# A change to a kernel

A Trainium2 kernel in raw Bass. Each change is traced through the code before it is run; then its result is given, and at the end why.

## The inputs

From the reference program:

~~~python
D_MODEL = 1024
BATCH = 1
SEQ = 256
DEPTH = 1
ATTN_HEADS = 8
HEAD_DIM = D_MODEL // 16
ATTN_WIDTH = ATTN_HEADS * HEAD_DIM
ROPE_DIM = HEAD_DIM // 4
ROPE_THETA = 500000.0
MOBA_BLOCK = 256
MOBA_TOP_K = 3
QUERY_CHUNK = 64
POOL_WINDOWS = (2, 4, 8, 16)
POOL_GROUPS = len(POOL_WINDOWS)
POOL_WIDTH = D_MODEL // 2
POOL_GROUP_DIM = POOL_WIDTH // POOL_GROUPS
N_BRANCHES = 2
IN_WIDTH = 3 * ATTN_WIDTH + POOL_WIDTH + N_BRANCHES * D_MODEL
D_FF = 2816
CONV_WIDTH = 3
EPS = 1e-6
NEG_INF = -1e30
DEPTH_2 = 2
MLA_HEADS = 8
MLA_NOPE = 64
MLA_ROPE = 32
MLA_V = 64
Q_LORA = 384
KV_LORA = 256
ROPE_BASE = 10000.0
DSA_HEADS = 8
DSA_DIM = 64
IDX_HEADS = 8
IDX_DIM = 32
TOPK_MAX = 256
D_MIX = MLA_HEADS * MLA_V + DSA_HEADS * DSA_DIM
N_EXPERTS = 16
N_GROUPS = 4
EXPERTS_PER_GROUP = N_EXPERTS // N_GROUPS
TOP_K_EXPERTS = 2
GROUP_SCORE_K = 2
D_FF_EXPERT = 512
ALPHA = (2.0 * DEPTH_2) ** 0.25
BETA = (8.0 * DEPTH_2) ** -0.25
Q_BLOCK = 128
LN_EPS = 1e-5
RMS_EPS = 1e-6
def setup_inputs(seed=0):
    out = dict(first_inputs(seed))
    for name, value in second_inputs(seed + 1).items():
        if name != "x":
            out[name + "_2"] = value
    return out
def setup_inputs(seed=0):
    import zlib
    import numpy as np
    out = dict(_drawn_inputs(seed))
    spreads = {}
    factors = {'norm_mix_g': 3.395,
     'q_norm_g': 8.0,
     'k_norm_g': 8.0,
     'norm_ffn_g': 2.992,
     'conv_b': 3.099,
     'q_norm_g_2': 8.0,
     'kv_norm_g_2': 8.0,
     'router_bias_2': 4.12}
    for name, (base, spread) in spreads.items():
        noise = np.random.default_rng([zlib.crc32(name.encode()), seed]).standard_normal(out[name].shape)
        drawn = base * np.exp(spread * noise) if base else spread * noise
        out[name] = __import__('jax').numpy.asarray(drawn.astype(out[name].dtype))
    for name, factor in factors.items():
        out[name] = (out[name] * factor).astype(out[name].dtype)
    return out
~~~

## The kernel

This version passes the check below. Parts that the changes do not touch are left out, as marked.

~~~python
from contextlib import ExitStack
import numpy as np
import concourse.bass as bass
from concourse import mybir
F32 = mybir.dt.float32
F32R = mybir.dt.float32r
BF16 = mybir.dt.bfloat16
ACT = mybir.ActivationFunctionType
ALU = mybir.AluOpType
AX = mybir.AxisListType
P = 128
SEQ, D = 256, 1024
# ... lines 13 to 55 left out
S_FFN = 24
S_FFN_LOOP = S_FFN + 2
N_FF = FFC // 2
S_BLOCK2 = S_FFN + 3 * N_FF
L_IN, L_IN_B, L_IN_C, L_QUP, L_UK, L_UV, L_O, L_MOE = 0, 4, 6, 7, 9, 10, 11, 15
PER_EXPERT = 6
PER_ROUND = PER_EXPERT * EXPERTS
PER_LAYER = L_MOE + PER_ROUND
S_SECOND = S_BLOCK2 + PER_LAYER
S_END = S_BLOCK2 + LAYERS * PER_LAYER
def in_wide_ring(n):
    return n >= S_BLOCK2 and (n - S_BLOCK2) % PER_LAYER >= L_O
def slot_of(n):
    if in_wide_ring(n):
        return ((n - S_BLOCK2) % PER_LAYER - L_MOE) % (2 * RING)
    return n % RING
def last_in_slot(n):
    first = n - (n - S_BLOCK2) % PER_LAYER + L_O
# ... lines 74 to 104 left out
SEMAPHORES = """x_in first_in params_in ln_in out_stored
# ... lines 106 to 120 left out
 router_w_hi router_w_lo router_parts parts_copied router_logits router_exp router_step routed counted places_step rounds_known rows_hi rows_lo""".split()
SEMAPHORES += [f"{name}_{layer}" for layer in range(LAYERS) for name in """
 one_hot places_moved gathered xg_hi xg_lo gate_low gate_added silu_done up_low up_added act_gated
 act_turned act_hi act_lo dispatched dispatch_copied expert_out""".split()]
# ... lines 125 to 165 left out
def build(nc, A, out):
    ctx = ExitStack()
    with ctx:
        def sb(name, shape, dt=F32):
            return ctx.enter_context(nc.sbuf_tensor(name, shape, dt))
        S = {name: ctx.enter_context(nc.semaphore(name)) for name in SEMAPHORES}
# ... lines 172 to 182 left out
        raw = sb("raw", [P, RING, SLAB])
# ... lines 184 to 212 left out
        before = const[:, C_BEFORE:C_BEFORE + P]
# ... lines 214 to 254 left out
        def layer_base(layer):
            return S_BLOCK2 + layer * PER_LAYER
# ... lines 257 to 305 left out
        def _(sp):
# ... lines 307 to 311 left out
                    sem, local = ring("lo_done", n)
# ... lines 313 to 347 left out
            load(S_BLOCK2 - 1, down_steps[N_FF - 1])
            for layer in range(LAYERS):
                b = layer_base(layer)
                w = A["w_in_2"][layer]
                for i in range(4):
                    load(b + L_IN + i, rows_of(w, 2 * i, 2, 0, D))
# ... lines 354 to 428 left out
        def _(act):
            w = Waits(act, S)
            split = [0]
# ... lines 432 to 437 left out
            def splits_to(n):
                while split[0] <= min(n, S_END - 1):
                    m = split[0]
                    short = (m - S_BLOCK2) % PER_LAYER if m >= S_BLOCK2 else -1
                    size = {L_IN_C: DC * (IN2 - D - 512), L_UK: 1024, L_UV: 1024}.get(short, SLAB)
                    size = 3 * 4 * MLA_D if short in (L_QUP, L_QUP + 1) else size
                    split_hi(m, size=size)
                    split[0] += 1
# ... lines 446 to 509 left out
                    if after:
                        after(i)
                units[0] += 2 * HEADS
            def save_half(n, name, saves):
                wait_slab(act, "slab_used", n)
                for dst, src in saves:
                    nc.scalar.copy(dst, src).then_inc(S[name], 1)
            params()
            act.wait_ge(S["x_in"], 16 * HALVES)
            squares([x[:, i, :] for i in range(HALVES)], lambda i: xn[:, i, :])
            w.next("turned_params")
            nc.scalar.copy(vec[:], bank[0][:, 0:V_N]).then_inc(S["params_copied"], 1)
            w.next("params_copied")
            feature_major(DC, lambda c: V_G1 + c)
            w.next("turned_params")
            nc.scalar.copy(conv[:].rearrange("p t c -> p (t c)"), bank[1][:, 0:(TAPS + 1) * 2 * FFC])\
                .then_inc(S["params_copied"], 1)
            splits_to(S_QK + 5)
            save_half(S_QK + 3, "qk_saved0", [(qk[:, 0, 512 * i:512 * (i + 1)], bank[i][:]) for i in range(2)])
            splits_to(S_VU + 5)
            save_half(S_VU + 3, "vu_saved0", [(vu[:, 0, 512 * i:512 * (i + 1)], bank[4 + i][:]) for i in range(2)])
            for i in range(8):
                splits_to(S_GATE + i + 2)
                act.wait_ge(S["slab_used"], S_GATE + i + 1)
                for c in range(2):
                    nc.scalar.activation(gates[:, 2 * i + c, :], bank[i % 4][:, c * SEQ:(c + 1) * SEQ], ACT.Sigmoid,
                                         bias=vec[:, V_BG + 2 * i + c:V_BG + 2 * i + c + 1])\
                        .then_inc(S["gates_saved"], 1)
            w.next("pooled_summed")
            for i in range(2):
                nc.scalar.copy(pooled[:, 2 * i:2 * i + 2, :],
                               bank[4 + i][:].rearrange("p (g t) -> p g t", g=2)).then_inc(S["pooled_copied"], 1)
            w.next("mixed_summed")
            for g in range(GROUPS):
                nc.scalar.activation(xs[:, 4 + g, 0:SEQ], bank[6 + g // 2][:, (g % 2) * SEQ:(g % 2 + 1) * SEQ],
                                     ACT.Copy, scale=vec[:, V_PS + g:V_PS + g + 1]).then_inc(S["mixed_hi"], 1)
            act.wait_ge(S["fills_set"], 3)
            for b in range(4):
                w.next("pairs_turned")
                src = bank[b % 2][:].rearrange("p (c t) -> p c t", c=2)
                if b < 2:
                    nc.scalar.copy(q_t[:, 2 * b:2 * b + 2, :], src).then_inc(S["pairs_copied"], 1)
                else:
                    for odd in range(2):
                        part = slice(HD * odd, HD * (odd + 1))
                        first = 4 * (b - 2) + odd
                        nc.scalar.copy(k_t[part, first:first + 3:2, :], src[part]).then_inc(S["pairs_copied"], 1)
            splits_to(S_BA + 2)
            attention()
            feature_major(4)
            splits_to(S_OUT + 1)
            for i in range(4):
                w.next("ab_summed")
                nc.scalar.copy(xs[:, 2 * i:2 * i + 2, 0:SEQ], mix[:, 2 * i:2 * i + 2, :]).then_inc(S["mixed_hi"], 1)
            splits_to(S_OUT + 3)
            w.next("x_updated", 4)
            squares([x[:, i, :] for i in range(HALVES)], lambda i: xn[:, i, :])
            splits_to(S_FFN)
            feature_major(DC, lambda c: V_G2 + c)
            def ffn_step(n, par, j, jj=None):
                first = jj is None
                split_hi(n + 1, jj, 6)
                split_hi(n + 2, jj, 6)
                for side, name in ((0, "tap2_g"), (1, "tap2_v")):
                    if side and not first:
                        split_hi(n + 3, jj, 6)
                    act.wait_ge(S["slab_used"], count(n + side + 1, jj, 6))
                    if not first:
                        act.wait_ge(S["act_lo"], j)
                    for c in range(2):
                        at = j * 2 + side * FFC + c
                        nc.scalar.activation(y[:, side, c, :], bank[side][:, c * SEQ:(c + 1) * SEQ], ACT.Identity,
                                             bias=conv[:, TAPS, bass.ds(at, 1)],
                                             scale=conv[:, 2, bass.ds(at, 1)]).then_inc(S[name], 1)
                act.wait_ge(S["taps_g"], j * 2 + 2)
                nc.scalar.activation(y[:, 0, :, :], y[:, 0, :, :], ACT.Silu).then_inc(S["silu_done"], 1)
                act.wait_ge(S["act_ready"], j + 1)
                nc.scalar.copy(act_s[:, par, :, 0:SEQ], y[:, 1, :, :]).then_inc(S["act_hi"], 1)
            ffn_step(S_FFN, 0, 0)
            with act.Fori(0, (N_FF - 1) // 2) as jj:
# ... lines 590 to 595 stand in the diff
                splits_to(b + L_IN + 5)
                save_half(b + L_IN + 3, "in_saved0",
                          [(proj[:, 0, 512 * i:512 * (i + 1)], bank[i][:]) for i in range(2)])
                splits_to(b + L_IN_C + 1)
                save_half(b + L_IN_B + 1, "in_saved0", [(proj[:, 0, D:D + 512], bank[4][:])])
                w.next("in_saved0", 3)
                parts = [(i, at, n) for at, n in ((0, Q_LORA), (AT_KVA, KV_LORA)) for i in range(HALVES)]
                squares([proj[:, i, at:at + n] for i, at, n in parts],
                        lambda k: xn[:, parts[k][0], parts[k][1]:parts[k][1] + parts[k][2]],
                        after=lambda k: w.next("in_saved1", 5) if k == 1 else None)
                feature_major(QC + KVC, lambda c: V_QA + QC * layer + c if c < QC else V_KVA + KVC * layer + c - QC)
                splits_to(b + L_UV)
                w.next("pads_zero", 2)
                for i in range(2):
                    save_half(b + L_QUP + i, "qup_saved0",
                              [(q_up[:, 0, 4 * i:4 * i + 4, 0:MLA_D],
                                bank[2 * i][:, 0:4 * MLA_D].rearrange("p (h d) -> p h d", h=4))])
                save_half(b + L_UK, "uk_saved0",
                          [(k_up[:, 0, :, 0:HD], bank[4][:].rearrange("p (h d) -> p h d", h=HEADS))])
                save_half(b + L_UV, "uv_saved0", [(value[:, 0, :], bank[6][:])])
                for i in range(3):
                    w.next("turned_b")
                    nc.scalar.copy(sparse_t[:, 4 * i:4 * i + 2, :],
                                   bank[6][:].rearrange("p (c t) -> p c t", c=2)).then_inc(S["copied_even"], 1)
                    w.skip("turned_b")
                n_idx = HALVES * IDX_HEADS
                for i in range(n_idx):
                    keys = P * (i // IDX_HEADS + 1)
                    w.next("idx_scores")
                    w.upto("idx_added", n_idx * layer + i - 1)
                    nc.scalar.activation(logit[:, i % 2, 0:keys], bank[i % 2][:, 0:keys], ACT.Relu,
                                         scale=IDX_D ** -0.5).then_inc(S["idx_relu"], 1)
                for i in range(4):
                    w.next("turned_a")
                    nc.scalar.copy(q_t[:, 2 * i:2 * i + 2, :], bank[6][:].rearrange("p (c t) -> p c t", c=2))\
                        .then_inc(S["copied_q"], 1)
                    w.skip("turned_a")
                attention()
                nc.scalar.copy(router_s[:, :, 0:EXPERTS], router_w[:]).then_inc(S["router_w_hi"], 1)
                attention(after=lambda i: splits_to(b + L_O + L_O_AFTER.index(i)) if i in L_O_AFTER else None)
                feature_major(DC)
                splits_to(b + L_O + 3)
                splits_to(b + L_MOE)
                centred_squares()
                feature_major(DC)
                splits_to(b + L_MOE + RING - 1)
                w.next("router_parts")
                nc.scalar.copy(logit_parts, bank[0][0:2 * EXPERTS, 0:SEQ]).then_inc(S["parts_copied"], 1)
                w.next("router_logits")
                nc.scalar.activation(route[:, 0, :], bank[1][:, 0:HALVES * EXPERTS], ACT.Exp, scale=-1.0)\
                    .then_inc(S["router_exp"], 1)
                nc.scalar.copy(x_rows[:, 0], x[:]).then_inc(S["rows_hi"], 1)
                base = b + L_MOE
                V = Visits(act, layer)
                def low_rows(dst, src, name):
                    nc.scalar.copy(dst, src[SLOTS:2 * SLOTS, :]).then_inc(V.sem(name), 1)
                def turned_hi(v, j):
                    V.upto("act_turned", v, j)
                    nc.scalar.copy(act_t[:, :, 0:SLOTS], bank[2][:, 0:4 * SLOTS].rearrange("p (c s) -> p c s", c=4))\
                        .then_inc(V.sem("act_hi"), 1)
                def out_copied(last_slab, j):
                    wait_slab(act, "slab_used", last_slab, j, GROUP_SLABS)
                    for i in range(2):
                        nc.scalar.copy(expert_out[:, i, :], bank[2 + i][:]).then_inc(V.sem("expert_out"), 1)
                def start(j):
                    pass
                def group(g, j, first):
                    if not first:
                        out_copied(base - 3, j)
                    for n in range(base, base if j is None else base + 3 if first else base + 1):
                        split_hi(n, j, GROUP_SLABS)
                    for f in range(4):
                        V.groups("gathered", j, f + 1, 4)
                        nc.scalar.copy(xg[:, :, 2 * f:2 * f + 2, 0:SLOTS],
                                       bank[f % 2][:].rearrange("p (c e s) -> p e c s", c=2, e=EPG))\
                            .then_inc(V.sem("xg_hi"), 1)
                    for i in range(EPG):
                        n = base + first_slab(i, first)
                        after = n + (4 if first and i == 0 else 6)
                        split_hi(n + 3, j, GROUP_SLABS)
                        wait_slab(act, "slab_used", n + 1, j, GROUP_SLABS)
                        V.upto("gate_added", i - 1, j)
                        low_rows(low_g, bank[0], "gate_low")
                        if after == n + 6:
                            split_hi(n + 4, j, GROUP_SLABS)
                        V.upto("gate_added", i, j)
                        nc.scalar.activation(hg, hg, ACT.Silu).then_inc(V.sem("silu_done"), 1)
                        if after == n + 6:
                            turned_hi(i - 1, j)
                        V.upto("dispatched", i, j)
                        nc.scalar.copy(slot_to_token[:, i % 2, :], bank[3][:, 0:SEQ])\
                            .then_inc(V.sem("dispatch_copied"), 1)
                        nc.scalar.copy(slot_gate[:, i % 2:i % 2 + 1], bank[3][:, bass.ds(g * EPG + (SEQ + i), 1)])\
                            .then_inc(V.sem("dispatch_copied"), 1)
                        if after == n + 6:
                            split_hi(n + 5, j, GROUP_SLABS)
                        split_hi(after, j, GROUP_SLABS)
                        wait_slab(act, "slab_used", n + 3, j, GROUP_SLABS)
                        low_rows(low_u, bank[1], "up_low")
                        split_hi(after + 1, j, GROUP_SLABS)
                        if i < EPG - 1:
                            if after == n + 6:
                                out_copied(n + 5, j)
                            split_hi(after + 2, j, GROUP_SLABS)
                def finish(j, j0):
                    out_copied(base + PER_ROUND - 3, j0)
# ... lines 702 to 707 stand in the diff
        def _(dve):
            w = Waits(dve, S)
            split = [0]
            tt = nc.vector.tensor_tensor
            def split_lo(n, j=None, per=0, size=SLAB):
                wait_slab(dve, "hi_done", n, j, per)
                tt(lo[:, n % RING, 0:size], raw_slots[slot_of(n)][:, 0:size], hi[:, n % RING, 0:size].bitcast(F32),
                   ALU.subtract).then_inc(ring("lo_done", n)[0], 1)
            def splits_to(n):
                while split[0] <= min(n, S_END - 1):
                    m = split[0]
                    short = (m - S_BLOCK2) % PER_LAYER if m >= S_BLOCK2 else -1
                    size = {L_IN_C: DC * (IN2 - D - 512), L_UK: 1024, L_UV: 1024}.get(short, SLAB)
                    size = 3 * 4 * MLA_D if short in (L_QUP, L_QUP + 1) else size
                    split_lo(m, size=size)
                    split[0] += 1
            def mean_square(parts, eps, signals):
                if signals:
                    w.next("squares_summed", signals)
                for i, (at, k, n) in enumerate(parts):
                    ins = nc.vector.tensor_scalar(stat[:, 1, at:at + k], stat[:, 0, at:at + k], 1.0 / n, eps,
                                                  ALU.mult, ALU.add)
                    if i == len(parts) - 1:
                        ins.then_inc(S["mean_square"], 1)
            fm = [0]
            def feature_major(chunks, gain=None):
                for b in range(0, chunks, 2):
                    k = min(2, chunks - b)
                    w.next("fm_hi", 1 if gain is None else k)
                    src = bank[6 + fm[0] % 2][:, 0:k * SEQ].rearrange("p (c t) -> p c t", c=k)
                    if gain is None:
                        tt(xs[:, b:b + k, SEQ:2 * SEQ], src, xs[:, b:b + k, 0:SEQ].bitcast(F32), ALU.subtract)\
                            .then_inc(S["fm_lo"], 1)
                    else:
                        for c in range(k):
                            ins = nc.vector.scalar_tensor_tensor(
                                out=xs[:, b + c, SEQ:2 * SEQ], in0=src[:, c, :],
                                scalar=vec[:, gain(b + c):gain(b + c) + 1],
                                in1=xs[:, b + c, 0:SEQ].bitcast(F32), op0=ALU.mult, op1=ALU.subtract)
                        ins.then_inc(S["fm_lo"], 1)
                    fm[0] += 1
            def rotate(x1, x2, c, s, tmp, shape, step="rope"):
                c, s = (t.unsqueeze(2).broadcast_to(shape) for t in (c, s))
                for dst, a, t in ((0, x1, c), (1, x2, s), (2, x2, c), (3, x1, s)):
                    tt(tmp(dst), a, t, ALU.mult).then_inc(S["rope_products"], 1)
                w.next("rope_products", 4)
                tt(x1, tmp(0), tmp(1), ALU.subtract).then_inc(S["rope_summed"], 1)
                tt(x2, tmp(2), tmp(3), ALU.add).then_inc(S["rope_summed"], 1)
            units = [0]
            def attention(scale, col, sparse=False, before=None, after=None):
                base = units[0]
                def logits(i):
                    half, h = divmod(i, HEADS)
                    keys = P * (half + 1)
                    m = mask[:, half, 0:keys]
                    if sparse:
                        w.upto("logits", base + i - 1)
                        nc.vector.scalar_tensor_tensor(out=prob_bias(i, keys), in0=dist[:, half, 0:keys],
                                                       scalar=SLOPES[h] / scale, in1=sel_score[:, half, 0:keys],
                                                       op0=ALU.mult, op1=ALU.add).then_inc(S["bias_ready"], 1)
                        w.next("bias_ready")
                        m = prob_bias(i, keys)
                    dve.wait_ge(S["scores"], base + i + 1)
                    w.upto("probs", base + i - 1)
                    nc.vector.tensor_tensor_reduce(logit[:, i % 2, 0:keys], bank[i % 2][:, 0:keys], m, -scale, 3e38,
                                                   ALU.add, ALU.min, row_min[:, i:i + 1]).then_inc(S["logits"], 1)
                def save(half):
                    at = slice(HEADS * half, HEADS * (half + 1))
                    dve.wait_ge(S["probs"], base + HEADS * (half + 1))
                    nc.vector.reciprocal(row_inv[:, at], row_sum[:, at]).then_inc(S["sums_inverted"], 1)
                    w.next("sums_inverted")
                    dve.wait_ge(S["weighted"], base + HEADS * (half + 1))
                    tt(xn[:, half, col:col + WIDTH].rearrange("p (h d) -> p h d", h=HEADS),
                       bank[4 + half][:].rearrange("p (h d) -> p h d", h=HEADS),
                       row_inv[:, at].unsqueeze(2).broadcast_to([P, HEADS, HD]), ALU.mult)\
                        .then_inc(S["heads_saved"], 1)
                for i in range(2 * HEADS):
                    if before:
                        before(i)
                    logits(i)
                    if after:
# ... lines 789 to 943 left out
            splits_to(S_QK + 5)
# ... lines 945 to 951 left out
            splits_to(S_VU + 2)
# ... lines 953 to 956 left out
            splits_to(S_VU + 5)
            save_half(S_VU + 3, "vu_saved1", [(vu[:, 1, 512 * i:512 * (i + 1)], bank[6 + i][:]) for i in range(2)])
            splits_to(S_GATE + 2)
# ... lines 960 to 962 left out
            splits_to(S_GATE + 3)
# ... lines 964 to 968 left out
            splits_to(S_GATE + 4)
            w.next("qk_gained", 2)
            four = qk.rearrange("p a (h d) -> p a h d", d=HD)
            shape = [P, HALVES, 2 * HEADS, ROPE1]
            def tmp1(i):
                n = HALVES * 2 * HEADS * ROPE1
                flat = xn[:].rearrange("p a n -> p (a n)")[:, i * n:(i + 1) * n]
                return flat.rearrange("p (a h d) -> p a h d", a=HALVES, d=ROPE1)
            rotate(four[:, :, :, 0:ROPE1], four[:, :, :, ROPE1:2 * ROPE1], cos1, sin1, tmp1, shape)
            splits_to(S_GATE + 9)
            w.next("mixed_hi", GROUPS)
            for g in range(GROUPS):
                nc.vector.scalar_tensor_tensor(
                    out=xs[:, 4 + g, SEQ:2 * SEQ], in0=bank[6 + g // 2][:, (g % 2) * SEQ:(g % 2 + 1) * SEQ],
                    scalar=vec[:, V_PS + g:V_PS + g + 1], in1=xs[:, 4 + g, 0:SEQ].bitcast(F32),
                    op0=ALU.mult, op1=ALU.subtract).then_inc(S["mixed_lo"], 1)
            splits_to(S_BA + 2)
            attention(SC1, 0)
            feature_major(4)
            splits_to(S_BP + 1)
            dve.wait_ge(S["gates_saved"], 2 * 8)
            for i in range(4):
                dve.wait_ge(S["slab_used"], S_BA + i // 2 + 1)
                tt(mix[:, 2 * i:2 * i + 2, :], bank[i][:].rearrange("p (c t) -> p c t", c=2),
                   gates[:, 2 * i:2 * i + 2, :], ALU.mult).then_inc(S["a_gated"], 1)
            for i in range(4):
                if i % 2 == 0:
                    splits_to(S_OUT + i // 2)
                dve.wait_ge(S["slab_used"], S_BP + i // 2 + 1)
                part = gates[:, DC + 2 * i:DC + 2 * i + 2, :]
                tt(part, bank[4 + i][:].rearrange("p (c t) -> p c t", c=2), part, ALU.mult)\
                    .then_inc(S["b_gated"], 1)
            w.next("a_gated", 4)
            w.next("b_gated", 4)
            for i in range(4):
                part = mix[:, 2 * i:2 * i + 2, :]
                tt(part, part, gates[:, DC + 2 * i:DC + 2 * i + 2, :], ALU.add).then_inc(S["ab_summed"], 1)
            for i in range(4):
                w.next("mixed_hi")
                tt(xs[:, 2 * i:2 * i + 2, SEQ:2 * SEQ], mix[:, 2 * i:2 * i + 2, :],
                   xs[:, 2 * i:2 * i + 2, 0:SEQ].bitcast(F32), ALU.subtract).then_inc(S["mixed_lo"], 1)
            splits_to(S_OUT + 3)
            def add_to_x(first):
                for i in range(4):
                    part = x[:, i // 2, 512 * (i % 2):512 * (i % 2 + 1)]
                    tt(part, part, bank[first + i][:], ALU.add).then_inc(S["x_updated"], 1)
                w.next("x_updated", 4)
            dve.wait_ge(S["slab_used"], S_OUT + 4)
            add_to_x(0)
            mean_square([(0, HALVES, D)], EPS_RMS, HALVES)
            w.next("rstd_ready")
            for i in range(HALVES):
                nc.vector.tensor_scalar(xn[:, i, :], x[:, i, :], stat[:, 2, i:i + 1], None, ALU.mult)\
                    .then_inc(S["normed"], 1)
            splits_to(S_FFN)
            feature_major(DC, lambda c: V_G2 + c)
            def ffn_step(n, par, j, jj=None):
                first = jj is None
                split_lo(n + 1, jj, 6)
                split_lo(n + 2, jj, 6)
                for side, name in ((0, "g"), (1, "v")):
                    if side and not first:
                        split_lo(n + 3, jj, 6)
                    dve.wait_ge(S["tap2_" + name], j * 2 + 2)
                    for t, done in ((1, "tap1_"), (0, "taps_")):
                        back = 2 - t
                        if t == 0:
                            dve.wait_ge(S["tap1_" + name], j * 2 + 2)
                        for c in range(2):
                            dst = y[:, side, c, back:SEQ]
                            nc.vector.scalar_tensor_tensor(
                                out=dst, in0=bank[side][:, c * SEQ:(c + 1) * SEQ - back],
                                scalar=conv[:, t, bass.ds(j * 2 + side * FFC + c, 1)], in1=dst,
                                op0=ALU.mult, op1=ALU.add).then_inc(S[done + name], 1)
                dve.wait_ge(S["silu_done"], j + 1)
                dve.wait_ge(S["taps_v"], j * 2 + 2)
                tt(y[:, 1, :, :], y[:, 0, :, :], y[:, 1, :, :], ALU.mult).then_inc(S["act_ready"], 1)
                dve.wait_ge(S["act_hi"], j + 1)
                tt(act_s[:, par, :, SEQ:2 * SEQ], y[:, 1, :, :], act_s[:, par, :, 0:SEQ].bitcast(F32), ALU.subtract)\
                    .then_inc(S["act_lo"], 1)
            ffn_step(S_FFN, 0, 0)
            with dve.Fori(0, (N_FF - 1) // 2) as jj:
# ... lines 1051 to 1056 stand in the diff
                b = layer_base(layer)
                feature_major(DC)
                splits_to(b + L_IN + 5)
                save_half(b + L_IN + 3, "in_saved1", [(proj[:, 1, 512 * i:512 * (i + 1)], bank[2 + i][:]) for i in range(2)])
                splits_to(b + L_IN_C + 1)
                save_half(b + L_IN_C, "in_saved1", [(proj[:, 1, D:D + 512], bank[5][:])])
                for i in range(HALVES):
                    nc.vector.tensor_copy(proj[:, i, D + 512:IN2], bank[6 + i][:, 0:IN2 - D - 512])\
                        .then_inc(S["in_saved1"], 1)
                w.next("in_saved1", 5)
                w.next("in_saved0", 3)
                mean_square([(0, 2, Q_LORA), (2, 2, KV_LORA)], EPS_RMS, 2 * HALVES)
                kr = proj[:, :, AT_KR:AT_KR + KR]
                spare4 = spare.rearrange("p (i n) -> p i n", i=4)
                def tmp_k(i):
                    return spare4[:, i, 0:HALVES * ROPE2].rearrange("p (a h d) -> p a h d", a=HALVES, h=1)
                kr4 = kr.unsqueeze(2)
                rotate(kr4[:, :, :, 0:ROPE2], kr4[:, :, :, ROPE2:KR], cos2, sin2, tmp_k, [P, HALVES, 1, ROPE2])
                nc.vector.tensor_scalar(idx_w[:], proj[:, :, AT_IW:IN2], IDX_HEADS ** -0.5, None, ALU.mult)\
                    .then_inc(S["idx_weights"], 1)
                w.next("rstd_ready")
                for p_, (at, n) in enumerate(((0, Q_LORA), (AT_KVA, KV_LORA))):
                    for i in range(HALVES):
                        nc.vector.tensor_scalar(xn[:, i, at:at + n], proj[:, i, at:at + n],
                                                stat[:, 2, 2 * p_ + i:2 * p_ + i + 1], None, ALU.mult)\
                            .then_inc(S["normed"], 1)
                feature_major(QC + KVC, lambda c: V_QA + QC * layer + c if c < QC else V_KVA + KVC * layer + c - QC)
                splits_to(b + L_UV)
                w.next("pads_zero", 2)
                w.next("rope_summed", 2 if layer else 4)
                nc.vector.tensor_copy(k_up[:, :, :, HD:MLA_D], kr.unsqueeze(2).broadcast_to([P, HALVES, HEADS, KR]))\
                    .then_inc(S["kr_spread"], 1)
                for i in range(2):
                    save_half(b + L_QUP + i, "qup_saved1",
                              [(q_up[:, 1, 4 * i:4 * i + 4, 0:MLA_D],
                                bank[2 * i + 1][:, 0:4 * MLA_D].rearrange("p (h d) -> p h d", h=4))])
                w.next("qup_saved0", 2)
                w.next("qup_saved1", 2)
                save_half(b + L_UK, "uk_saved1",
                          [(k_up[:, 1, :, 0:HD], bank[5][:].rearrange("p (h d) -> p h d", h=HEADS))])
                save_half(b + L_UV, "uv_saved1", [(value[:, 1, :], bank[7][:])])
                def tmp_q(i):
                    return spare4[:, i, :].rearrange("p (a h d) -> p a h d", a=HALVES, h=HEADS)
                rotate(q_up[:, :, :, HD:HD + ROPE2], q_up[:, :, :, HD + ROPE2:MLA_D], cos2, sin2, tmp_q,
                       [P, HALVES, HEADS, ROPE2])
                w.skip("rope_summed", 2)
                for i in range(3):
                    w.next("turned_b", 2)
                    nc.vector.tensor_copy(sparse_t[:, 4 * i + 2:4 * i + 4, :], bank[7][:].rearrange("p (c t) -> p c t", c=2))\
                        .then_inc(S["copied_odd"], 1)
                w.next("idx_weights")
                score = sel_score
                for i in range(HALVES * IDX_HEADS):
                    half, h = divmod(i, IDX_HEADS)
                    keys = P * (half + 1)
                    dst = score[:, half, 0:keys]
                    w.next("idx_relu")
                    weight = idx_w[:, half, h:h + 1]
                    if h == 0:
                        nc.vector.tensor_scalar(dst, logit[:, i % 2, 0:keys], weight, None, ALU.mult)\
                            .then_inc(S["idx_added"], 1)
                    else:
                        nc.vector.scalar_tensor_tensor(out=dst, in0=logit[:, i % 2, 0:keys], scalar=weight, in1=dst,
                                                       op0=ALU.mult, op1=ALU.add).then_inc(S["idx_added"], 1)
                    w.next("idx_added")
                for half in range(HALVES):
                    keys = P * (half + 1)
                    dst = score[:, half, 0:keys]
                    tt(dst, dst, mask[:, half, 0:keys], ALU.add).then_inc(S["idx_masked"], 1)
                for i in range(4):
                    w.next("turned_a", 2)
                    nc.vector.tensor_copy(k_t[:, 2 * i:2 * i + 2, :], bank[7][:].rearrange("p (c t) -> p c t", c=2))\
                        .then_inc(S["copied_k"], 1)
                w.next("idx_masked", HALVES)
                assert KEEP // 8 == HEADS
                def largest(i):
                    half = i // HEADS
                    if i:
                        w.next("topk_step")
                    nc.vector.max(best, score[:, half, 0:P * (half + 1)]).then_inc(S["topk_step"], 1)
                def take(i):
                    dst = score[:, i // HEADS, 0:P * (i // HEADS + 1)]
                    w.next("topk_step")
                    nc.vector.match_replace(dst, best, dst, TAKEN).then_inc(S["topk_step"], 1)
                attention(SC_MLA, 0, before=largest, after=take)
                w.next("topk_step")
                for half in range(HALVES):
                    keys = P * (half + 1)
                    dst = score[:, half, 0:keys]
                    nc.vector.tensor_scalar(dst, dst, TAKEN * 0.5, -NEG, ALU.is_le, ALU.mult).then_inc(S["sel_step"], 1)
                w.next("sel_step", HALVES)
                for half in range(HALVES):
                    keys = P * (half + 1)
                    dst = score[:, half, 0:keys]
                    nc.vector.scalar_tensor_tensor(out=dst, in0=dst, scalar=NEG, in1=mask[:, half, 0:keys],
                                                   op0=ALU.add, op1=ALU.add).then_inc(S["sel_step"], 1)
                w.next("sel_step", HALVES)
                w.next("router_w_hi")
                tt(router_s[:, :, EXPERTS:2 * EXPERTS], router_w[:], router_s[:, :, 0:EXPERTS].bitcast(F32),
                   ALU.subtract).then_inc(S["router_w_lo"], 1)
                attention(SC_DSA, WIDTH, sparse=True,
                          after=lambda i: splits_to(b + L_O + L_O_AFTER.index(i)) if i in L_O_AFTER else None)
                feature_major(DC)
                splits_to(b + L_O + 3)
                wait_slab(dve, "slab_used", b + L_O + 3)
                for norm in range(2):
                    if norm:
                        feature_major(DC)
                        splits_to(b + L_MOE + 1)
                        router()
                        splits_to(b + L_MOE + 2)
                        w.next("rows_hi")
# ... lines 1169 to 1174 stand in the diff
                        nc.vector.scalar_tensor_tensor(out=part, in0=part, scalar=ALPHA,
                                                       in1=bank[4 * norm + i][:], op0=ALU.mult, op1=ALU.add,
                                                       accum_out=stat[:, 0, i:i + 1]).then_inc(S["ln_added"], 1)
                    w.next("ln_added", 4)
                    tt(stat[:, 1, 0:2], stat[:, 0, 0:4:2], stat[:, 0, 1:4:2], ALU.add).then_inc(S["ln_mean_step"], 1)
                    w.next("ln_mean_step")
                    nc.vector.tensor_scalar(stat[:, 1, 2:4], stat[:, 1, 0:2], -1.0 / D, None, ALU.mult)\
                        .then_inc(S["ln_mean_step"], 1)
                    w.next("ln_mean_step")
                    w.next("ln_in", 32)
                    for i in range(HALVES):
                        nc.vector.scalar_tensor_tensor(out=xn[:, i, :], in0=x[:, i, :], scalar=stat[:, 1, 2 + i:3 + i],
                                                       in1=ln_gb[:, 0, :], op0=ALU.add, op1=ALU.mult)\
                            .then_inc(S["ln_scaled"], 1)
                    w.next("squares_summed", HALVES)
                    nc.vector.tensor_scalar(stat[:, 1, 0:2], stat[:, 0, 4:6], 1.0 / D, EPS_LN, ALU.mult, ALU.add)\
                        .then_inc(S["mean_square"], 1)
                    w.next("rstd_ready")
                    w.next("ln_scaled", HALVES)
                    for i in range(HALVES):
                        nc.vector.scalar_tensor_tensor(out=x[:, i, :], in0=xn[:, i, :], scalar=stat[:, 2, i:i + 1],
# ... lines 1196 to 1202 stand in the diff
            mm = nc.tensor.matmul
            def turn(dst, src):
                return nc.tensor.transpose(dst, src, ident[0:src.shape[0], 0:src.shape[0]])
            fm = [0]
            def feature_major(chunks, src):
                for b in range(0, chunks, 2):
                    w.upto("fm_lo", fm[0] - 1)
                    for c in range(b, min(b + 2, chunks)):
                        for half in range(HALVES):
                            at = (c - b) * SEQ + half * P
                            ins = turn(bank[6 + fm[0] % 2][:, at:at + P], src(c, half))
                    ins.then_inc(S["fm_turned"], 1)
                    fm[0] += 1
            def fm_ready():
                w.upto("fm_lo", fm[0])
            def products(out_, lhs_hi, lhs_lo, rhs_hi, rhs_lo, first, last):
                mm(out_, lhs_hi, rhs_hi, start=first, stop=False)
                mm(out_, lhs_lo, rhs_hi, start=False, stop=False)
                return mm(out_, lhs_hi, rhs_lo, start=False, stop=last)
            def token_major(n, slabs, k_per, widths, banks, chunk=0, lhs=xs, j=None, per=0, open_=True, close=True,
                            ready=None):
                for s in range(slabs):
                    if ready:
                        ready()
                    wait_slab(pe, "lo_done", n + s, j, per)
                    wh, wl = (slab_of(t, n + s, k_per)(sum(widths)) for t in (hi, lo))
                    for k in range(k_per):
                        kk = s * k_per + k
                        first, last = open_ and kk == 0, close and kk == slabs * k_per - 1
                        for half in range(HALVES):
                            at = half * P
                            a_hi = lhs[:, chunk + kk, at:at + P]
                            a_lo = lhs[:, chunk + kk, SEQ + at:SEQ + at + P]
                            for i, width in enumerate(widths):
                                c0 = sum(widths[:i])
                                ins = products(banks[half][i][:, 0:width], a_hi, a_lo, wh[:, k, c0:c0 + width],
                                               wl[:, k, c0:c0 + width], first, last)
                    ins.then_inc(ring("slab_used", n + s)[0], 1)
            def feature_slab(n, k_chunks, columns, banks, chunk=0, j=None, per=0):
                wait_slab(pe, "lo_done", n, j, per)
                wh, wl = (slab_of(t, n, k_chunks)(columns) for t in (hi, lo))
                for c in range(columns // P):
                    dst = banks[c // 2][:, (c % 2) * SEQ:(c % 2 + 1) * SEQ]
                    for k in range(k_chunks):
                        x_hi, x_lo = xs[:, chunk + k, 0:SEQ], xs[:, chunk + k, SEQ:2 * SEQ]
                        col = slice(c * P, (c + 1) * P)
                        mm(dst, wh[:, k, col], x_hi, start=k == 0, stop=False)
                        mm(dst, wh[:, k, col], x_lo, start=False, stop=False)
                        ins = mm(dst, wl[:, k, col], x_hi, start=False, stop=k == k_chunks - 1)
                ins.then_inc(ring("slab_used", n)[0], 1)
            units = [0]
            def attention(q, k, v):
                base, n = units[0], 2 * HEADS
                def score(i):
                    half, h = divmod(i, HEADS)
                    if i >= 2:
                        pe.wait_ge(S["logits"], base + i - 1)
                    keys = P * (half + 1)
                    mm(bank[i % 2][:, 0:keys], q(h, half), k(h)[:, 0:keys], start=True, stop=True)\
                        .then_inc(S["scores"], 1)
                def flip(i):
                    pe.wait_ge(S["probs"], base + i + 1)
                    if i >= 2:
                        pe.wait_ge(S["probs_turned"], base + i - 1)
                    for c in range(i // HEADS + 1):
                        ins = turn(bank[2 + i % 2][:, c * P:(c + 1) * P], prob[:, i % 2, c * P:(c + 1) * P])
                    ins.then_inc(S["flipped"], 1)
                def weigh(i):
                    half, h = divmod(i, HEADS)
                    pe.wait_ge(S["probs_turned"], base + i + 1)
                    for c in range(half + 1):
                        ins = mm(bank[4 + half][:, h * HD:(h + 1) * HD], prob_t[:, i % 2, c, :], v(h, c),
                                 start=c == 0, stop=c == half)
                    ins.then_inc(S["weighted"], 1)
                for i in range(n + 3):
                    if i < n:
                        score(i)
                    if 2 <= i < n + 2:
                        flip(i - 2)
                    if i >= 3:
# ... lines 1283 to 1368 left out
            down(S_BLOCK2 - 1, 0, N_FF)
            close_acc()
            w.next("x_updated", 8)
            for layer in range(LAYERS):
# ... lines 1373 to 1375 left out
                token_major(b + L_IN, 4, 2, [512, 512], halves4)
# ... lines 1377 to 1565 left out
~~~

## The check

Each version is built for the chip and then run in the instruction-level simulator with its race detector on. The run must end, and the outputs must be finite and agree with the reference within bounds. A version can fail by a data race, a semaphore race, a deadlock, NaN or inf, wrong values, a read of memory that it has not written, or a refusal by the build. The simulator fills memory that was never written with NaN and refuses most reads of bytes that still belong to an earlier tile.

## Change 1, to the kernel above

~~~diff
--- before.py
+++ after.py
@@ -590,6 +590,7 @@
                 for s in range(2):
                     ffn_step(S_FFN_LOOP + 3 * s, (1 + s) % 2, jj * 2 + (1 + s), jj)
             split[0] = S_BLOCK2
+            splits_to(S_BLOCK2 + L_IN + 1)
             for layer in range(LAYERS):
                 b = layer_base(layer)
                 feature_major(DC)
@@ -702,6 +703,7 @@
                     turned_hi(EPG - 1, j)
                     out_copied(base + PER_ROUND - 1, j0)
                 more = over_experts(act, layer, start, group, finish)
+                splits_to(b + PER_LAYER + 1)
                 split[0] = b + PER_LAYER
                 centred_squares()
         @block.vector
@@ -1051,6 +1053,7 @@
                 for s in range(2):
                     ffn_step(S_FFN_LOOP + 3 * s, (1 + s) % 2, jj * 2 + (1 + s), jj)
             split[0] = S_BLOCK2
+            splits_to(S_BLOCK2 + L_IN + 1)
             w.next("acc_closed")
             add_to_x(4)
             for layer in range(LAYERS):
@@ -1169,6 +1172,8 @@
                         tt(x_rows[:, 1], x[:], x_rows[:, 0].bitcast(F32), ALU.subtract).then_inc(S["rows_lo"], 1)
                         places()
                         experts(b, layer)
+                        split[0] = b + PER_LAYER
+                        splits_to(b + PER_LAYER + 1)
                         w.next("acc_closed")
                     for i in range(4):
                         part = x[:, i // 2, 512 * (i % 2):512 * (i % 2 + 1)]
@@ -1196,7 +1201,6 @@
                                                        in1=ln_gb[:, 1, :], op0=ALU.mult, op1=ALU.add)\
                             .then_inc(S["ln_done"], 1)
                     w.next("ln_done", HALVES)
-                split[0] = b + PER_LAYER
         @block.tensor
         def _(pe):
             w = Waits(pe, S)
~~~

### Trace

1. Hunks, in order.
 - ACT before the layers: after `split[0] = S_BLOCK2`, `splits_to(S_BLOCK2 + L_IN + 1)` issues two hi splits early (`raw` to `hi`, `hi_done`).
 - ACT after `over_experts`: `splits_to(b + PER_LAYER + 1)` is placed before `split[0] = b + PER_LAYER`.
 - DVE before `w.next("acc_closed")`: two lo splits early (`lo`, `lo_done`).
 - DVE after `experts(b, layer)`: `split[0] = b + PER_LAYER`, then `splits_to(b + PER_LAYER + 1)`.
 - DVE end of layer: the old assignment to `split[0]` is removed.

2. First ACT hunk. `L_IN` is 0, so slabs S_BLOCK2 and S_BLOCK2+1 are split. The FFN steps use direct `split_hi`. With FFC = 22, N_FF is 11; the last trip has jj = 4, s = 1, n = S_FFN+2+3+24 = S_FFN+29, and n+3 = S_FFN+32 = S_BLOCK2-1. The cursor is then set to S_BLOCK2, so nothing is repeated or missed. The later `splits_to(b + L_IN + 5)` continues at S_BLOCK2+2. Numbering is intact.

3. Third hunk, DVE. Its FFN loop also ends at S_BLOCK2-1. `splits_to` takes S_BLOCK2 and +1, each behind `wait_slab(dve, "hi_done", n, ...)`. Could this hold back `add_to_x(4)` and form a cycle? The matching hi splits are the next ones in ACT's queue, before its `feature_major`, and do not need `x_updated`. The body of `split_hi` and the loads' waits are left out, so slot reuse is not fully visible. No cycle shows in the printed lines.

4. Fourth hunk, DVE. The order is assign, then split: for layer 0 it takes slabs b+111 and b+112 (PER_LAYER = 15 + 6*16 = 111). For layer 1, b+111 = S_END, and `min(n, S_END - 1)` makes the loop empty. Removing the later assignment is needed: it would rewind the cursor by two. The next layer's `splits_to(b + L_IN + 5)` goes on from +2. This side is consistent.

5. Second hunk, ACT. What is the cursor when the new call runs? The last printed call before the experts is `splits_to(b + L_MOE + RING - 1)`, leaving `split[0] = b + 15 + RING`. Inside `group`, splits are direct `split_hi(n, j, GROUP_SLABS)` calls; none touches `split[0]`. `finish` calls `out_copied` and `turned_hi` only. The body of `over_experts` is left out, but `split` is a local list of this ACT function and is not among its arguments.

6. Run by hand, layer 0: the target is b+112, the start is b+15+RING. The loop issues b+15+RING, b+16+RING, ..., b+110, then b+111 and b+112. That is 96-RING expert slabs split a second time, plus the two wanted. Then `split[0] = b + PER_LAYER` rewinds, so b+111 and b+112 are split again by the next layer's `splits_to(b + L_IN + 5)`. In layer 1 the clamp stops at S_END-1, which still repeats 96-RING slabs.

7. Do waits hold the repeated splits safe? `finish` ends with `out_copied(base + PER_ROUND - 1, j0)`, which waits on `slab_used` of the last expert slab. Any wait tied to these old slab numbers has therefore already been reached and orders nothing new. Each repeat writes `hi[:, n % RING]` and adds to the slot's `hi_done`.

8. Consumer side. DVE's `split_lo(b+111)` waits on `hi_done` for that slab, then reads `hi[:, n % RING]`. If slab b+111 counts on the same semaphore as the repeats (the body of `ring` is left out), the first repeated split already supplies the one increment expected from slab b+111. DVE may then pass while ACT is still writing further repeats into the same `hi` slot. No printed wait makes ACT await the DVE read. The engines run in parallel and are ordered only by semaphores, as the Trainium skill's architecture overview states, so this would then be an unordered write and read of SBUF.

9. The input side has the same trouble. The load of b+111 into `raw` can go ahead once the true previous user of the slot is finished, since no count covers the repeats. The repeats read `raw_slots[slot_of(n)]` for old n, with slots 0 to 2*RING-1, while DMA may refill some of them. PE also reads `hi` after DVE's `lo_done`, while ACT may rewrite it through the second b+111 split.

10. Is it a semaphore race instead? The excess increments on each `hi_done` come from the single ACT queue, which is strict FIFO by the skill's tensor page, so a wait is met by a definite increment, only the wrong one. Is it a hang? Surplus counts only make `>=` waits easier. Wrong values could follow, but the unordered access comes first.

11. Forecast: the three other places close. The ACT call before the cursor reset re-splits about ninety expert slabs, inflates `hi_done`, and leaves `hi` and `raw` accesses unordered against DVE, PE and the loads. The race detector is expected to report a data race around the end of layer 0's experts. The unseen `split_hi` and `over_experts` leave a small doubt.

Verdict before the run: it fails with a data race (chance of passing: 4 in 100).

### Result

The version failed with a data race.

~~~text
RaceCondition: Single-core race (core 0)
READ(raw) without proper synchronization with prior op WRITE(raw) that updates raw_in0_b to 16, but this READ only waited on raw_in0_b >= 0. The prior op is SDMA packets on HWDGE queue of SP (qSPDynamicHW) engines 0,1,2,3,4,5,6,7,8,9,10,11,12,13,14,15 (#170 on engine 0).
Prior Instruction I-684 :  SP DMACopy wait:S[lo_done]>=R[SP_tmp_681] out=[dt.float32@raw_set:[[6144, 128], [1024, 2], [1, 1024]]] in=[dt.float32@in_w_in_2_set+1646592:[[1608, 128], [205824, 2], [1, 1024]]] queue=qSPDynamicHW mode=Copy oob_is_err=True cce_op=AluOpType.bypass single_packet=False ant_dge_precooked=True  update:S[raw_in0_b]+=16
Current Instruction I-3049 : ACT TensorCopy wait:S[slab_used]>=76 out=[dt.float32r@hi_set:[[6144, 128], [1, 2048]]] in=[dt.float32@raw_set:[[6144, 128], [1, 2048]]]  update:S[hi_done]++1
~~~

## Trying a fix

Step 6 found this fault and step 9 its `raw` side. I-684 loads layer 1's first slab, raising `raw_in0_b` to 16. I-3049's `slab_used>=76` likely marks an old slab's repeated split by ACT, which never awaits that load. Setting the cursor before the call removes the repeats.

~~~diff
--- before.py
+++ after.py
@@ -704,6 +704,6 @@
                     out_copied(base + PER_ROUND - 1, j0)
                 more = over_experts(act, layer, start, group, finish)
+                split[0] = b + PER_LAYER
                 splits_to(b + PER_LAYER + 1)
-                split[0] = b + PER_LAYER
                 centred_squares()
         @block.vector
~~~

ACT now issues exactly `b + PER_LAYER` and the next slab, as DVE does, and the next layer continues two slabs on. In layer 1 the clamp makes the call empty. No count changes. The remaining risk is in left-out lines: a load queued behind work that needs the layer's last norm, or storage shared with `hi` or `lo` while they are filled early. The same early pair before layer 0 raised no error before this message, so the risk is small. Chance of passing: 90 in 100.

The patched version passed the check.

The run confirms the cursor's order as the fault and shows no second one behind it; the patched version was not run on a chip. The patch cures the fault and gives up nothing of the change: slabs b+111 and b+112 are still split early. The other hunks passed together with this one and were not tested alone.

## Why change 1 failed

The rule comes from the message: a read and a DMA write of the same bytes must be ordered, for example by having the read wait, directly or through another engine's signal, for the DMA's full completion count, or by issuing the DMA only after the read is done. The repeat has neither order. Before the change no `splits_to` stood between the expert splits and `split[0] = b + PER_LAYER`, so the stale cursor was never used. A chip could be harmed: the skill's overview calls unsynchronised access a real hazard, and a repeat can read a `raw` slot while the next layer's load writes it (not run).

The trace in hindsight. The forecast was right. Steps 5 and 6 decided it, and step 9 names the reported pair, a repeat's read of `raw` against the load of b+111.

Step 7 is false in "adds to the slot's `hi_done`": the message shows a counter with no slot number, `S[hi_done]++1`. Step 10's "each `hi_done`" holds only if it does not mean one per slot. Whether slab b+111 raises the same counter is not printed, since the body of `ring` is left out.

The result settles the doubt over the unseen `over_experts` and `split_hi` for this fault: the repeats are issued, and the reported one does not wait for the new load. Step 8's claim that a repeat supplies the increment expected from slab b+111, and so DVE's early pass, rests on the unseen `wait_slab` and `ring` and is not reported; the patched version has no repeats, so the question falls away. Step 10's ranking of the race ahead of wrong values was a guess.

To carry over. When a call that advances a cursor is added beside a line that resets that cursor, compute the cursor's value at the call, especially where intervening work bypasses it, and list the items the call will then issue.
